# Attention, retention and gated feed-forward block over 1024 tokens in float32

A Trainium2 kernel in Tile, and a series of changes to it. Each change is traced through the code, then its result is given.

The kernel runs one layer on transposed activations held as [128, 512] tiles, 70 of which share tag `u` in SBUF. Most large products split each operand into a high and a low float32r part and add three matmuls per block. The output and feed-forward products use seven-product schemes whose partial results accumulate in PSUM banks from `pj` and `pa`, four slots each. A list `steps` drives the later phases: each step runs its due low halves, the prefetches in `at`, the matmuls, the evacuation, the statistics in `post`, the `late0` and `late1` items and the delayed work in `held`. Tile derives the semaphores from the reads and writes, and slots pass on when the last access to a tile is done.

## The inputs

The reference program's inputs, by name, type and shape:

~~~text
x: float32 [1, 1024, 1024]
norm_mix: float32 [1, 1024]
w_in: float32 [1, 1024, 5888]
att_sinks: float32 [1, 8]
ret_gn_gain: float32 [1, 1024]
w_att_o: float32 [1, 512, 1024]
w_ret_o: float32 [1, 1024, 1024]
w_out: float32 [1, 1024, 1024]
norm_ffn: float32 [1, 1024]
w_gate: float32 [1, 1024, 2816]
w_up: float32 [1, 1024, 2816]
w_down: float32 [1, 2816, 1024]
final_norm: float32 [1024]
~~~

## The kernel

This version passes the check below. Parts that the changes do not touch are left out, as marked.

~~~python
from contextlib import ExitStack
import numpy as np
import concourse.bass as bass
import concourse.tile as tile
from concourse import mybir
from concourse.masks import make_identity
from concourse._compat import with_exitstack
F32 = mybir.dt.float32
F32R = mybir.dt.float32r
AF = mybir.ActivationFunctionType
ALU = mybir.AluOpType
P = 128
S = 1024
D = 1024
FF = 2816
KD = D // P
NH = 2
HT = S // NH
NB = S // P
NF = FF // P
EPS = 1e-6
@with_exitstack
def trunk(ctx, tc, xT, gmix, gffn, ggn, gfin, sinks, w_in, w_rv, w_att_o, w_ret_o, w_out,
# ... lines 24 to 26 left out
    U_AK, U_AV, U_AQ, U_GR, U_GA, U_RQ, U_RK, U_RG = 0, 1, 2, 6, 14, 22, 26, 30
    const = ctx.enter_context(tc.tile_pool(name="const", bufs=1))
    sm = ctx.enter_context(tc.tile_pool(name="sm", bufs=3))
    up = ctx.enter_context(tc.tile_pool(name="up", bufs=NSLOT))
    wst = ExitStack()
    wp = wst.enter_context(tc.tile_pool(name="wp", bufs=4))
    dr = ctx.enter_context(tc.tile_pool(name="dr", bufs=1, space=bass.MemoryType.DRAM))
    pj = ctx.enter_context(tc.tile_pool(name="pj", bufs=4, space=bass.MemoryType.PSUM))
    pa = ctx.enter_context(tc.tile_pool(name="pa", bufs=4, space=bass.MemoryType.PSUM))
    def ut(name, dt=F32):
        return up.tile([P, HT], dt, tag="u", name=name)
    def bank(name):
        return pj.tile([P, 512], F32, tag="pj", name=name)
    def abank(name):
        return pa.tile([P, 512], F32, tag="pa", name=name)
    def cload(src, name, pool=None, dt=F32):
        t = (pool or const).tile(list(src.shape), dt, name=name)
        nc.gpsimd.dma_start(t, src)
        return t
    gmix_s = const.tile([P, KD], F32, name="gmix_s")
    nc.scalar.dma_start(gmix_s, gmix)
    ident = const.tile([P, P], F32, name="ident")
    make_identity(nc, ident)
    ones = const.tile([P, 1], F32, name="ones")
    nc.gpsimd.memset(ones, 1.0)
    mhalf = const.tile([P, 4], F32, name="mhalf")
    nc.gpsimd.memset(mhalf, -0.5)
    d_m1 = dr.tile([KD, NH, P, HT], F32, name="d_m1")
    d_gr = dr.tile([KD, NH, P, HT], F32, name="d_gr")
    d_on = dr.tile([KD, NH, P, HT], F32, name="d_on")
    d_x2 = dr.tile([KD, NH, P, HT], F32, name="d_x2")
    d_X = dr.tile([7, NF // 2, P, HT], F32, name="d_X")
    d_M = dr.tile([7, KD // 2, P, HT], F32, name="d_M")
    d_WS = dr.tile([KD // 2, 4, P, KD // 2 * P], F32, name="d_WS")
    d_S = dr.tile([2, KD // 2, P, NF // 2 * P], F32, name="d_S")
    def low(out, raw, hi, eng=None):
        (eng or nc.vector).tensor_tensor(out=out, in0=raw, in1=hi.bitcast(F32), op=ALU.subtract)
    def split(raw, hi, lo, eng=None):
        nc.scalar.copy(out=hi, in_=raw)
        low(lo, raw, hi, eng)
    def wpart(w, a, b=1024, eng=None):
        hi, lo, raw, src = w
        c = slice(a, min(b, src.shape[1]))
        nc.sync.dma_start(raw[:, c], src[:, c])
        split(raw[:, c], hi[:, c], lo[:, c], eng)
    def wload(src, name, defer=False):
# ... lines 73 to 75 left out
        raw = wp.tile([P, 1024], F32, tag="raw", name=name + "_r", bufs=2)
        hi = wp.tile([P, 1024], F32R, tag="whi", name=name + "_h")
        lo = wp.tile([P, 1024], F32R, tag="wlo", name=name + "_l")
# ... lines 79 to 82 left out
    def mm3(ps, wh, wl, xh, xl, start, stop):
        nc.tensor.matmul(ps, lhsT=wh, rhs=xh, start=start, stop=False)
        nc.tensor.matmul(ps, lhsT=wh, rhs=xl, start=False, stop=False)
        nc.tensor.matmul(ps, lhsT=wl, rhs=xh, start=False, stop=stop)
# ... lines 87 to 94 left out
    def gained(src, g, name):
        hi = ut(name + "_h", F32R)
        lo = ut(name + "_l", F32R)
        nc.scalar.activation(hi, src, AF.Copy, scale=g)
        nc.vector.scalar_tensor_tensor(out=lo, in0=src, scalar=g, in1=hi.bitcast(F32), op0=ALU.mult, op1=ALU.subtract)
        return hi, lo
    def square_acc(acc, src, first, name):
        if first:
            nc.scalar.activation(acc, src, AF.Square)
        else:
            sq = ut(name)[:, :src.shape[1]]
            nc.scalar.activation(sq, src, AF.Square)
            nc.gpsimd.tensor_tensor(out=acc, in0=acc, in1=sq, op=ALU.add)
    between = []
    def tick():
        if between:
            between.pop(0)()
    def rstd_mms(accs, n, name, bank=bank):
        pss = bank(name + "_s")
        return pss, [lambda t=t, a=a, acc=acc: nc.tensor.matmul(
            pss[:, t:t + 1], lhsT=acc[:, t * P:(t + 1) * P], rhs=ones, start=a == 0, stop=a == len(accs) - 1,
            skip_group_check=True) for t in range(n // P) for a, acc in enumerate(accs)]
    def rstd_sum(accs, n, name, r=None, bank=bank):
        pss, mms = rstd_mms(accs, n, name, bank)
        for f in mms:
            f()
        return rstd_end(pss, n, name, r)
    def rstd_end(pss, n, name, r=None):
        nb = n // P
        if r is None:
            r = sm.tile([P, 4], F32, tag="rstd", name=name + "_r")[:, :nb]
        nc.vector.tensor_scalar(out=r, in0=pss[:, :nb], scalar1=1.0 / D, scalar2=EPS, op0=ALU.mult, op1=ALU.add)
        nc.gpsimd.tensor_tensor(out=r, in0=r, in1=mhalf[:, :nb], op=ALU.pow)
        return r
    def rstd_bcast(r, n, name, bank=bank):
        nb = n // P
        psb = bank(name + "_b")
        for t in range(nb):
            nc.tensor.matmul(psb[:, t * P:(t + 1) * P], lhsT=r[:, t:t + 1].broadcast_to([P, P]), rhs=ident,
                             start=True, stop=True)
        return psb[:, :n]
    xv = xT.rearrange("(k p) (h c) -> k h p c", p=P, h=NH)
    ov = outT.rearrange("(k p) c -> k p c", p=P)
    wz = const.tile([P, 256], mybir.dt.bfloat16, name="wz")
# ... lines 139 to 143 left out
    bc1 = [wp.tile([P, HT], F32, name=f"bc1{a}", bufs=1) for a in range(NH)]
    rn = const.tile([P, NB], F32, name="rn")
# ... lines 146 to 150 left out
    def xload(k, half):
        t = ut(f"x{k}{half}")
        lastx[0] = nc.sync.dma_start(t, xv[k, half])
        xs[k][half] = t
        hT[k][half] = gained(t, gmix_s[:, k:k + 1], f"z{k}{half}")
    def kv_step(ps, w, k, half):
        c = slice(k * P, (k + 1) * P)
        xh, xl = hT[k][half]
        mm3(ps, w[0][:, c], w[1][:, c], xh, xl, k == 0, k == KD - 1)
    W = {}
# ... lines 161 to 163 left out
    for half in range(NH):
        pk_.append(bank(f"ak_p{half}"))
        pv_.append(abank(f"av_p{half}"))
        for k in range(KD):
            xload(k, half)
# ... lines 169 to 178 left out
            else:
                kv_step(pv_[half], wv, k, half)
                if k == 5:
                    rr = [rstd_sum([accs[0]], HT, "rs10", rn[:, 0:4], abank)]
        if half == 0:
            kv_step(pv_[half], wv, KD - 2, half)
            kv_step(pv_[half], wv, KD - 1, half)
        if half == 1:
# ... lines 187 to 189 left out
            region.close()
        acc = ut(f"ssq{half}")
        for k in range(KD):
            square_acc(acc, xs[k][half], k == 0, f"sq{k}{half}")
        accs.append(acc)
    gffn_s = cload(gffn, "gffn_s")
    ggn_s = cload(ggn, "ggn_s")
# ... lines 197 to 199 left out
    def times_rstd(out, ps, half, scale=None):
        if scale is None:
            nc.vector.tensor_tensor(out=out, in0=ps, in1=bc1[half], op=ALU.mult)
        else:
            nc.vector.scalar_tensor_tensor(out=out, in0=ps, scalar=scale, in1=bc1[half], op0=ALU.mult, op1=ALU.mult)
    SG = {}
    def store(dst, t):
        nc.scalar.dma_start(dst, t)
# ... lines 208 to 215 left out
    with tc.tile_pool(name="kp", bufs=1) as kp:
        mask_s = cload(c_mask, "mask_s", kp, mybir.dt.int32)
        mT_s = cload(c_mT, "mT_s", kp)
        KH = [kp.tile([P, S], F32R, name=f"KH{g}") for g in range(2)]
        KL = [kp.tile([P, S], F32R, name=f"KL{g}") for g in range(2)]
        vT = []
        def kv_evac(half):
            hs = slice(half * HT, (half + 1) * HT)
            for g in range(2):
                r = slice(64 * g, 64 * g + 64)
                kd = ut(f"kd{g}{half}")
                ro = slice(64 * (1 - g), 64 * (1 - g) + 64)
                nc.vector.tensor_tensor(out=kd[r], in0=pk_[half][r], in1=bc1[half][r], op=ALU.mult)
                nc.scalar.copy(out=kd[ro], in_=kd[r])
                split(kd, KH[g][:, hs], KL[g][:, hs])
            t = ut(f"avT{half}")
            times_rstd(t, pv_[half], half)
            return t
        def v_prep(t, half):
            ps = abank(f"vn_p{half}")
            for b in range(4):
                nc.tensor.transpose(ps[:, b * P:(b + 1) * P], t[:, b * P:(b + 1) * P], ident)
# ... lines 238 to 241 left out
        Q = {}
        B = {}
# ... lines 244 to 252 left out
        def q_evac(i, half, ps):
# ... lines 254 to 256 left out
            for g in range(2):
                a = slice(64 * g, 64 * g + 64)
                o = slice(64 * (1 - g), 64 * (1 - g) + 64)
                qq = ut(f"Q{i}{half}{g}", F32R)
                nc.scalar.copy(out=qq[a], in_=t[a])
                low(qq[o], t[a], qq[a])
                q.append(qq)
            Q[i, half] = q
        def q_chunk(i, half):
            q_evac(i, half, q_mm(i, half))
# ... lines 267 to 273 left out
        U = {}
        def s1(i, half, n2):
            if n2 == 0:
                U[i, half] = [sm.tile([P, 8], F32, tag=tg, name=f"{tg}{i}{half}") for tg in ("mx", "sums")] + [[]]
# ... lines 278 to 280 left out
            for m in range(2):
                nn = 2 * n2 + m
                n = 4 * half + nn
                ps = abank(f"sc{i}{n}")
                lo = P if n == 0 else 0
                for g in range(2):
                    ks = slice((n - 1) * P + lo, (n + 1) * P)
                    o = ps[:, g * 256 + lo:(g + 1) * 256]
                    lq = q[g][:, nn * P:(nn + 1) * P]
                    nc.tensor.matmul(o, lhsT=lq, rhs=KH[g][:, ks], start=True, stop=False)
                    nc.tensor.matmul(o, lhsT=lq, rhs=KL[g][:, ks], start=False, stop=True)
                pv = ps.rearrange("p (g b j) -> p g b j", g=2, b=2)
                sv = st[:, m * 256:(m + 1) * 256]
                s3 = sv.rearrange("p (g j) -> p g j", g=2)
                nc.scalar.copy(out=s3, in_=pv[:, :, 1, :])
                if n > 0:
                    nc.vector.copy_predicated(s3, mask_s.rearrange("p (g j) -> p g j", g=2), pv[:, :, 0, :])
                bt = B[i][:, 256:] if n == 0 else B[i][:, :256]
                for g in range(2):
                    c = slice(g * P, (g + 1) * P)
                    nc.vector.tensor_tensor_reduce(
                        out=sv[:, c], in0=sv[:, c], in1=bt[:, c], scale=1.0,
                        scalar=sink_s[:, 4 * g + i:4 * g + i + 1], op0=ALU.add, op1=ALU.max,
                        accum_out=mx[:, 2 * nn + g:2 * nn + g + 1])
            sts.append(st)
            js = slice(4 * n2, 4 * n2 + 4)
            nm = sm.tile([P, 4], F32, tag="nm", name=f"nm{i}{half}{n2}")
            es = sm.tile([P, 4], F32, tag="es", name=f"es{i}{half}{n2}")
# ... lines 309 to 324 left out
        PM = {}
        def s2(i, half, n2):
            pt = abank(f"pt{i}{half}{n2}")
            for c in range(4):
                cs = slice(c * P, (c + 1) * P)
# ... lines 330 to 341 left out
        def s3(i, half, n2):
            if n2 == 0:
                att[i][half] = ut(f"ath{i}{half}", F32R), ut(f"atl{i}{half}", F32R)
            ah, al = att[i][half]
            po = abank(f"po{i}{half}{n2}")
            for m in range(2):
                n = 4 * half + 2 * n2 + m
# ... lines 349 to 369 left out
        def fill(n=1):
            for _ in range(n):
                fills.pop(0)()
        def bc_store(half, r):
            nc.scalar.copy(out=bc1[half], in_=rstd_bcast(r, HT, f"rs1{half}", abank))
        bc_store(0, rr[0])
        pq = q_mm(0, 0)
        vt0 = kv_evac(0)
        q_evac(0, 0, pq)
        pq = q_mm(0, 1)
        r = rstd_sum([accs[1]], HT, "rs11", rn[:, 4:8], abank)
        fill()
        bc_store(1, r)
        vt1 = kv_evac(1)
        q_evac(0, 1, pq)
        after.close()
        units = [(i, h, n2) for i in range(4) for h in range(NH) for n2 in range(2)]
        for u in range(len(units) + 2):
            if u < len(units):
                s1(*units[u])
            if u == 0:
                fill()
                v_prep(vt0, 0)
            if u == 2:
                v_prep(vt1, 1)
            if 0 <= u - 1 < len(units):
                fill()
                s2(*units[u - 1])
            if u == 0 or (0 <= u - 2 < len(units)):
                if u % 2 == 0:
                    fill()
            if 0 <= u - 2 < len(units):
                s3(*units[u - 2])
        NGA = 8 - len(fills)
    rp = wst.enter_context(tc.tile_pool(name="rp", bufs=1))
    dt_s = cload(c_dt, "dt_s", rp)
    dq_s = cload(c_dq, "dq_s", rp)
    def weight_sums(m):
        a21, a22, a11, a12 = [ut(f"ws{m}{i}") for i in range(4)]
        for i, t in enumerate((a21, a22, a11, a12)):
            nc.sync.dma_start(t, w_out[m, :, i * 512:(i + 1) * 512])
        for i, (o, a, b) in enumerate(((a22, a21, a22), (a21, a21, a11), (a11, a22, a11), (a12, a11, a12))):
            nc.vector.tensor_tensor(out=o, in0=a, in1=b, op=ALU.add)
            store(d_WS[m, (0, 2, 1, 3)[i]], o)
# ... lines 414 to 426 left out
    RT = {}
    KSC = float(np.float32(128.0) ** np.float32(-0.5))
# ... lines 429 to 458 left out
    def r4(t):
        return t.rearrange("p (c i) -> p c i", c=4)
    def r1(h, half):
        qT, kT = RT["q", h, half], RT["k", h, half]
        pk = abank(f"pk{h}{half}")
        ps = abank(f"rs{h}{half}")
        for c in range(4):
            cs = slice(c * P, (c + 1) * P)
# ... lines 467 to 481 left out
    def vch(h, c):
        vh, vl = RT["v", h, c // 2]
        cs = slice((c % 2) * 256, (c % 2 + 1) * 256)
        return vh[:, cs], vl[:, cs]
    def r2a(h, half):
        kh, kl = RT["kn", h, half]
        for c2 in range(2):
            pst = abank(f"rst{h}{half}{c2}")
            cs_ = [c for c in (4 * half + 2 * c2, 4 * half + 2 * c2 + 1) if c < NB - 1]
            for c in cs_:
                cs = slice((c % 4) * P, (c % 4 + 1) * P)
                mm3(pst[:, (c % 2) * 256:(c % 2 + 1) * 256], kh[:, cs], kl[:, cs], *vch(h, c), True, True)
            for c in cs_:
                dst = pst[:, (c % 2) * 256:(c % 2 + 1) * 256]
                new = rp.tile([P, 256], F32, tag="state", name=f"state{h}{c}", bufs=2)
# ... lines 497 to 502 left out
                shl = rp.tile([P, 512], F32R, tag="shl", name=f"shl{h}{c}", bufs=5)
                split(new, shl[:, :256], shl[:, 256:])
                RT["sh", h, c + 1] = shl
    def r2b(h, half):
# ... lines 507 to 509 left out
        for c2 in range(2):
            pso = abank(f"ro{h}{half}{c2}")
            y = ut(f"y{h}{half}{c2}")
            mv = sm.tile([P, 2, 2], F32, tag="mv", name=f"mv{h}{half}{c2}")
            for cc in range(2):
# ... lines 515 to 518 left out
                if c > 0:
                    st = RT["sh", h, c]
                    mm3(o, qh[:, cs], ql[:, cs], st[:, :256], st[:, 256:], False, True)
            for cc in range(2):
                o = pso[:, cc * 256:(cc + 1) * 256]
                bst = sm.tile([P, 6], F32, tag="bst", name=f"bst{h}{half}{c2}{cc}")
                nc.vector.bn_stats(out=bst, in_=o)
                nc.vector.bn_aggr(out=mv[:, cc], in_=bst)
            rs = sm.tile([P, 2], F32, tag="rs2", name=f"rs2{h}{half}{c2}")
# ... lines 528 to 535 left out
    def r3(h, half):
        ys = RT["y", h, half]
        for f in range(2):
            pt = abank(f"yt{h}{half}{f}")
            for c in range(4):
                nc.tensor.transpose(pt[:, c * P:(c + 1) * P],
# ... lines 542 to 559 left out
    def proj_chunks(h):
        c = [lambda w=w, hf=hf: rqk_chunk(h, hf, w) for w in ("q", "k") for hf in range(NH)]
        return c + [lambda c2=c2: rv_chunk(h, c2) for c2 in range(4)]
# ... lines 563 to 585 left out
    hn = [[None, None] for _ in range(KD)]
    bc2 = [ut(f"bc2{half}") for half in range(NH)]
    accs2 = [[], []]
    x2t = [[None, None] for _ in range(KD)]
    QN = ["b11", "b21", "t2", "t3", "t4", "t1", "b22"]
    STAGES = list(zip((1, 2, 6, 7, 4, 5, 3), QN))
    held, now, lowq = [], [0], []
    MG, MW, MT = {}, {}, {}
    def m_load(b, half):
        sg = ut(f"sgr{b}{half}")
        m1 = ut(f"m1r{b}{half}")
        nc.sync.dma_start(sg, d_gr[b, half])
        nc.sync.dma_start(m1, d_m1[b, half])
        MG[b, half] = sg, m1
    def m_gate(b, half):
        nc.scalar.activation(MG[b, half][0], MG[b, half][0], AF.Sigmoid)
    def m_raw(b):
        MW[b] = fraw(w_ret_o[b].rearrange("p k c -> p (k c)"), f"wro{b}_r")
    def m_cut(b):
        MW[b] = [fsplit(MW[b][:, c:c + 512], f"wro{b}{c}") for c in (0, 512)]
# ... lines 606 to 621 left out
        def two(t1):
            t2, t4 = names(2), get(1, 0)
            nc.vector.tensor_tensor(out=t2, in0=get(1, 1), in1=t1, op=ALU.add)
            nc.vector.tensor_tensor(out=t4, in0=t4, in1=t2, op=ALU.subtract)
            put("t2", t2, 2)
            put("t4", t4, 2)
        return one, two
    def m_keep(j):
        return lambda q, t, d: held.append((now[0] + d - 1, lambda: store(d_M[QN.index(q), j], t)))
    def m_evac(b, half):
        sg, m1 = MG.pop((b, half))
        nc.vector.tensor_tensor(out=sg, in0=MT[b, half], in1=sg, op=ALU.mult)
        nc.vector.tensor_tensor(out=m1, in0=m1, in1=sg, op=ALU.add)
        MT[b, half] = m1
        j = b // 2
        if (b % 2, half) != (0, 1):
            m_keep(j)({(0, 0): "b11", (1, 0): "b21", (1, 1): "b22"}[b % 2, half], m1, 1)
        if b % 2 and half:
            one, two = four_sums(lambda r, c: MT[2 * j + r, c], m_keep(j), lambda i: ut(f"m{i}s{j}"))
            two(one())
    MX = {q: [None] * (KD // 2) for q in QN}
    MR, OW, OB, N2 = {}, {}, {}, {}
    def ox_load(q, j):
        if (q, j) == ("b11", KD // 2 - 1):
            MR[q, j] = MT[KD - 2, 0]
            return
        t = ut(f"mr{q}{j}")
        nc.sync.dma_start(t, d_M[QN.index(q), j])
        MR[q, j] = t
    def ox_hi(q, j):
        hl = ut(f"M{q}{j}h", F32R), ut(f"M{q}{j}l", F32R)
        nc.scalar.copy(out=hl[0], in_=MR[q, j])
        MX[q][j] = hl
    def ox_lo(q, j):
        low(MX[q][j][1], MR.pop((q, j)), MX[q][j][0])
    def ow_raw(k, m):
        c = lambda i: w_out[m, :, i * 512:(i + 1) * 512]
        src = {1: lambda: c(2), 2: lambda: c(3), 4: lambda: c(1), 5: lambda: d_WS[m, 0], 6: lambda: d_WS[m, 1],
               7: lambda: d_WS[m, 2], 3: lambda: d_WS[m, 3]}[k]()
        t = fr.tile([P, 1024], F32, tag="fraw", name=f"or{k}{m}", bufs=4)[:, :512]
        nc.sync.dma_start(t, src)
        OW[k, m] = t
    def ow_cut(k, m):
        OW[k, m] = fsplit(OW[k, m], f"ow{k}{m}")
    def o_mm(k, q, m):
        b = {2: 1, 3: 5}.get(k, k)
        if k not in (2, 3):
            OB[b, m] = (bank if b in (1, 5) else abank)(f"o{b}_{m}")
        product(OB[b, m], OW[k, m], MX[q], k not in (2, 3), True)
    def o_x(b, half):
        t = ut(f"x2{b}{half}")
        nc.sync.dma_start(t, xv[b, half])
        x2t[b][half] = t
    def o_done(b, half, last):
        t = x2t[b][half]
        held.append((now[0] + 1, lambda: store(d_x2[b, half], t)))
        held.append((now[0] + 1, lambda: o_square(b, half, last)))
    def o_square(b, half, last):
        t, acc = x2t[b][half], accs2[half]
        if last or not acc:
            acc.append(ut(f"ssq2{b}{half}"))
            nc.scalar.activation(acc[-1], t, AF.Square)
        else:
            square_acc(acc[0], t, False, f"sq2{b}{half}")
    def o_evac(k, m):
        tt = nc.vector.tensor_tensor
        ps = OB[{2: 1, 3: 5}.get(k, k), m]
        x11, x12, x21, x22 = [x2t[2 * m + r][c] for r in range(2) for c in range(NH)]
        if k == 1:
            N2[m] = ut(f"on{m}")
            nc.scalar.copy(out=N2[m], in_=ps)
        elif k == 2:
            tt(out=x11, in0=ps, in1=x11, op=ALU.add)
            o_done(2 * m, 0, False)
        elif k == 6:
            tt(out=N2[m], in0=ps, in1=N2[m], op=ALU.subtract)
            tt(out=x12, in0=x12, in1=N2[m], op=ALU.subtract)
        elif k == 7:
            tt(out=N2[m], in0=ps, in1=N2[m], op=ALU.add)
            tt(out=x21, in0=x21, in1=N2[m], op=ALU.add)
            tt(out=x22, in0=x22, in1=N2[m], op=ALU.add)
        elif k == 4:
            tt(out=x21, in0=ps, in1=x21, op=ALU.add)
            o_done(2 * m + 1, 0, False)
        elif k == 5:
            tt(out=x22, in0=x22, in1=ps, op=ALU.subtract)
            o_done(2 * m + 1, 1, False)
        else:
            tt(out=x12, in0=ps, in1=x12, op=ALU.add)
            o_done(2 * m, 1, m == 3)
    def normed(b, half):
        t = x2t[b][half]
        nc.vector.scalar_tensor_tensor(out=t, in0=t, scalar=gf_[:, b:b + 1], in1=bc2[half],
                                       op0=ALU.mult, op1=ALU.mult)
        hn[b][half] = t
    def bc2_store(half, r):
        nc.scalar.copy(out=bc2[half], in_=rstd_bcast(r, HT, f"rs2{half}", abank))
    NJ = KD // 2
    X7 = {q: [None] * NJ for q in ("b11", "b21", "b22", "t1", "t2", "t3", "t4")}
    def xhi(q, j, t):
        hl = ut(f"X{q}{j}h", F32R), ut(f"X{q}{j}l", F32R)
        nc.scalar.copy(out=hl[0], in_=t)
        X7[q][j] = hl
    def xlo(q, j, t):
        low(X7[q][j][1], t, X7[q][j][0])
    fst = ExitStack()
    fr = fw = fx = None
    NFILL, LEAD = 8, 6
    def wt(name):
        return fx.tile([P, HT], F32, tag="wt", name=name, bufs=NWT)
    def fraw(src, name):
        t = fr.tile([P, 1024], F32, tag="fraw", name=name, bufs=4)
        nc.sync.dma_start(t, src)
        return t
    def fsplit(src, name):
        n = src.shape[1]
        hi = fw.tile([P, 512], F32R, tag="fwh", name=name + "_h", bufs=8)[:, :n]
        lo = fw.tile([P, 512], F32R, tag="fwl", name=name + "_l", bufs=8)[:, :n]
        nc.scalar.copy(out=hi, in_=src)
        lowq.append(lambda: low(lo, src, hi))
        return hi, lo
    def lows():
        for f in lowq:
            f()
        lowq.clear()
    def fsum(a, b, name):
        t = fr.tile([P, 512], F32, tag="fsum", name=name, bufs=4)
        nc.vector.tensor_tensor(out=t, in0=a, in1=b, op=ALU.add)
        return t
    E = mybir.EngineType
# ... lines 752 to 754 left out
    def ahead(k, f):
        at.setdefault(max(k, 0), []).append(f)
    def open_pools():
        nonlocal fr, fw, fx
        wst.close()
        fx = fst.enter_context(tc.tile_pool(name="fx", bufs=1, reuse_waits="tile"))
        fr = fst.enter_context(tc.tile_pool(name="fr", bufs=1, reuse_waits="tile"))
        fw = fst.enter_context(tc.tile_pool(name="fw", bufs=1, reuse_waits="tile"))
    NOEVAC = lambda: None
# ... lines 764 to 768 left out
            ahead(k - 3, lambda b=b, half=half: m_load(b, half))
            ahead(k - 1, lambda b=b, half=half: m_gate(b, half))
            if half == 0 and b > 2:
                ahead(k - 4, lambda b=b: m_raw(b))
                ahead(k - 3, lambda b=b: m_cut(b))
            steps.append([lambda b=b, half=half: m_mm(b, half), lambda b=b, half=half: m_evac(b, half)])
    def first():
        open_pools()
        for b in (1, 2):
            m_raw(b)
        for b in (1, 2):
            m_cut(b)
        lows()
        m_evac(0, 0)
        m_evac(0, 1)
    steps[0][1], steps[1][1] = NOEVAC, first
    NM0 = len(steps)
    for si, (k, q) in enumerate(STAGES):
        for m in range(4):
            t = len(steps)
            r = max(t - LEAD - 2, NM0 - 3 + (t - NM0) // 2)
            ahead(r, lambda a=(k, m): ow_raw(*a))
            ahead(max(t - LEAD, r + 1), lambda a=(k, m): ow_cut(*a))
            if si == 0:
                ahead(NM0 - 3 + m // 3, lambda a=(q, m): ox_load(*a))
                ahead(NM0 - 2 + m // 3, lambda a=(q, m): ox_hi(*a))
                ahead(NM0 - 2 + m // 3, lambda a=(q, m): ox_lo(*a))
            if si + 1 < len(STAGES):
                nq = STAGES[si + 1][1]
                ahead(t - 3, lambda a=(nq, m): ox_load(*a))
                ahead(t - 1, lambda a=(nq, m): ox_hi(*a))
                ahead(t, lambda a=(nq, m): ox_lo(*a))
            for b, half in {2: [(0, 0)], 6: [(0, 1)], 7: [(1, 0), (1, 1)]}.get(k, []):
                ahead(t - 2, lambda b=2 * m + b, half=half: o_x(b, half))
            steps.append((lambda a=(k, q, m): o_mm(*a), lambda a=(k, m): o_evac(*a)))
    NWO = len(steps)
    def product(ps, w, xs, start, stop):
        for j, (xh, xl) in enumerate(xs):
            c = slice(j * P, (j + 1) * P)
            for i, (a, x) in enumerate(((0, xh), (0, xl), (1, xh))):
                nc.tensor.matmul(ps, lhsT=w[a][:, c], rhs=x, start=start and j == 0 and i == 0,
                                 stop=stop and j == len(xs) - 1 and i == 2, skip_group_check=True)
                tick()
    A21, A22 = slice(0, 512), slice(512, 1024)
    A11, A12 = A21, A22
    SIL, AT = {}, {}
    def keep(q, p, t, d):
        held.append((now[0] + d, lambda: store(d_X[QN.index(q), p], t)))
    def again(p):
        t = ut(f"a0{p}")
        nc.sync.dma_start(t, d_X[0, p])
        AT[p, 0, 0] = t
    def token_sums(p, i):
        if i == 0:
            AT[p] = four_sums(lambda r, c: AT[p, r, c], lambda q, t, d: keep(q, p, t, d), lambda i: wt(f"a{i}{p}"))
            AT[p, "t1"] = AT[p][0]()
        else:
            AT[p][1](AT[p, "t1"])
    class Unit:
        def __init__(self, src, name, p, gate):
            self.src, self.name, self.p, self.gate, self.s = src, name, p, gate, {}
        def raw(self, key):
            c = slice(0, 1024) if key[:2] == "ra" else slice(1024, 2048)
            self.s[key] = fraw(self.src[:, c], f"{self.name}_{key}")
        def cut(self, key, src):
            self.s[key] = fsplit(src, f"{self.name}_{key}")
        def add(self, key, a, b):
            self.s[key] = fsum(a, b, f"{self.name}_{key}")
        def done(self, r, c, t):
            if self.gate:
                s = ut(f"fs{self.p}{r}{c}") if (r, c) == (0, 0) else t
                nc.scalar.activation(s, t, AF.Silu)
                SIL[self.p, r, c] = s
            else:
                s = SIL.pop((self.p, r, c))
                nc.vector.tensor_tensor(out=s, in0=t, in1=s, op=ALU.mult)
                AT[self.p, r, c] = s
                if (r, c) == (1, 1) and 2 * self.p < NFILL:
                    held.append((now[0], lambda: again(self.p)))
                if (r, c) != (0, 1):
                    keep({(0, 0): "b11", (1, 1): "b22", (1, 0): "b21"}[r, c], self.p, s, 3)
                else:
                    for i in range(2):
                        held.append((now[0] + 1 + i, lambda i=i: token_sums(self.p, i)))
        def mm(self, k):
            s, n = self.s, self.name
            get = {1: bank, 6: abank, 7: abank, 5: bank, 4: abank}.get(k)
            b = {2: 1, 3: 5}.get(k, k)
            if get:
                s["b", k] = get(f"{n}_{k}")
            w, q = {1: ("a11", "b11"), 2: ("a12", "b21"), 3: ("w4", "b22"), 4: ("a22", "t4"), 5: ("w1", "t1"),
                    6: ("w2", "t2"), 7: ("w3", "t3")}[k]
            product(s["b", b], s[w], X7[q], k not in (2, 3), True)
        def evac(self, k):
            s, n = self.s, self.name
            tt = nc.vector.tensor_tensor
            if k == 1:
                s["p1"] = (wt if self in units[:3] else ut)(n + "_p1")
                nc.scalar.copy(out=s["p1"], in_=s["b", 1])
            elif k == 2:
                self.done(0, 0, s["b", 1])
            elif k == 6:
                s["n"] = s["p1"]
                tt(out=s["n"], in0=s["b", 6], in1=s["p1"], op=ALU.subtract)
            elif k == 7:
                s["m"] = wt(n + "_m")
                tt(out=s["m"], in0=s["n"], in1=s["b", 7], op=ALU.add)
            else:
                r, c = {5: (1, 1), 4: (1, 0), 3: (0, 1)}[k]
                t = ut(f"{n}_c{k}")
                if k == 5:
                    tt(out=t, in0=s["m"], in1=s["b", 5], op=ALU.subtract)
                elif k == 4:
                    tt(out=t, in0=s["m"], in1=s["b", 4], op=ALU.add)
                else:
                    tt(out=t, in0=s["b", 5], in1=s["n"], op=ALU.subtract)
                self.done(r, c, t)
# ... lines 886 to 901 left out
        def sums(self, k, rb):
# ... lines 903 to 909 left out
            else:
                self.add("s4", s["s2"], s[rb][:, A12])
    units = [Unit(w[p], f"f{k}{p}", p, k == "g") for p in range(NF // 2) for w, k in ((w_gate, "g"), (w_up, "u"))]
    fsteps = []
    for i in range(NFILL):
        fsteps.append((units[i], 1))
        if i > 0:
            fsteps.append((units[i - 1], 2))
    fsteps.append((units[NFILL - 1], 2))
    for i, u in enumerate(units):
        fsteps += [(u, k) for k in ((6, 7, 5, 4, 3) if i < NFILL else (1, 6, 2, 7, 5, 4, 3))]
    for k, (u, q) in enumerate(fsteps, NWO):
        steps.append((lambda u=u, q=q: u.mm(q), lambda u=u, q=q: u.evac(q)))
        full = u not in units[:NFILL]
        rb = "rb" if full else "rc"
        if q == 1:
            ahead(k - LEAD - 3, lambda u=u: u.raw("rb"))
            if full:
                ahead(k - LEAD - 2, lambda u=u: u.raw("ra"))
                for d, i in ((1, 1), (0, 2), (-1, 3), (-3, 4)):
                    ahead(k - LEAD - d, lambda u=u, i=i: u.sums(i, "rb"))
        if q == 6 and not full:
            ahead(k - LEAD - 4, lambda u=u: u.raw("ra"))
            ahead(k - LEAD - 3, lambda u=u: u.raw("rc"))
            for d, i in ((2, 1), (1, 2), (0, 3), (-2, 4)):
                ahead(k - LEAD - d, lambda u=u, i=i: u.sums(i, "rc"))
        ahead(k - LEAD, lambda u=u, q=q, rb=rb: u.prep(q, "rb" if q in (1, 2) else rb))
    class Items:
        def __init__(self):
            self.l, self.due, self.i = [], [], 0
        def add(self, f):
            self.l.append(f)
        def split(self, q, j, t, d=2):
            n = len(self.l)
            self.due += [(n + d - 1, lambda: xhi(q, j, t())), (n + d + 1, lambda: xlo(q, j, t()))]
        def take(self, n):
            for _ in range(n):
                for f in [f for i, f in self.due if i <= self.i]:
                    f()
                self.due = [(i, f) for i, f in self.due if i > self.i]
                if self.l:
                    self.l.pop(0)()
                self.i += 1
    def tt2(out, name, a, b, op):
        out[0] = ut(name) if name else a()
        nc.vector.tensor_tensor(out=out[0], in0=a(), in1=b(), op=op)
    late0, late1 = Items(), Items()
    for b in range(KD):
        late0.add(lambda b=b: normed(b, 0))
        late0.split("b21" if b % 2 else "b11", b // 2, lambda b=b: hn[b][0])
    T = [[[None] for _ in range(5)] for _ in range(NJ)]
    for j in range(NJ):
# ... lines 962 to 980 left out
    NG, NM = NF // 2, KD // 2
    PIECES = [range(0, 4), range(4, 8), range(8, 11)]
    ND = len(steps)
    XD = {q: [None] * NG for q in QN}
    XR, DW, DB, SB = {}, {}, {}, {}
# ... lines 986 to 988 left out
    def x_load(q, j):
        if (q, j) == ("b11", NG - 1):
            XR[q, j] = AT[j, 0, 0]
            return
        t = ut(f"r{q}{j}")
        nc.sync.dma_start(t, d_X[QN.index(q), j])
        XR[q, j] = t
    def x_hi(q, j):
        hl = ut(f"D{q}{j}h", F32R), ut(f"D{q}{j}l", F32R)
        nc.scalar.copy(out=hl[0], in_=XR[q, j])
        XD[q][j] = hl
    def x_lo(q, j):
        low(XD[q][j][1], XR.pop((q, j)), XD[q][j][0])
    def dw_raw(k, m, pc):
# ... lines 1003 to 1005 left out
        a = fr.tile([P, 1024], F32, tag="fraw", name=f"dr{k}{m}{pc}", bufs=4)
# ... lines 1007 to 1011 left out
    def dw_sum(k, m, pc):
        r = DW[k, m, pc]
        c = slice(PIECES[pc][0] * P, (PIECES[pc][-1] + 1) * P)
        for i in range(1, len(r)):
            t = fr.tile([P, 512], F32, tag="fsum", name=f"dt{k}{m}{pc}{i}", bufs=4)[:, :len(PIECES[pc]) * P]
            nc.vector.tensor_tensor(out=t, in0=r[0], in1=r[i], op=ALU.add)
            r[0] = t
            if k == 6:
                held.append((now[0] + 1, lambda t=t: store(d_S[1, m, :, c], t)))
    def s1_raw(m, pc):
        js = PIECES[pc]
        n = len(js) * P
        c = slice(js[0] * P, js[0] * P + n)
        a = fr.tile([P, 1024], F32, tag="fraw", name=f"ds{m}{pc}", bufs=4)
# ... lines 1026 to 1028 left out
    def s1_sum(m, pc):
        a, n, c = DW.pop(("s1", m, pc))
        t = a[:, :n]
        nc.vector.tensor_tensor(out=t, in0=a[:, :n], in1=a[:, 512:512 + n], op=ALU.add)
        held.append((now[0] + 1, lambda: store(d_S[0, m, :, c], t)))
    def dw_cut(k, m, pc):
        r = DW.pop((k, m, pc))[0]
        SB[k, m, pc] = fsplit(r, f"dw{k}{m}{pc}")
    def d_mm(k, q, m, pc, cs):
        b = {2: 1, 3: 5}.get(k, k)
        if pc == 0 and k not in (2, 3):
            DB[b, m] = (bank if b in (1, 5) else abank)(f"d{b}_{m}")
        xs_ = [(h[:, cs], l[:, cs]) for h, l in (XD[q][j] for j in PIECES[pc])]
        product(DB[b, m][:, cs], SB[k, m, pc], xs_, pc == 0 and k not in (2, 3), pc == 2)
    def x2load(b, half):
        t = ut(f"y{b}{half}")
        nc.sync.dma_start(t, d_x2[b, half])
        x2[b][half] = t
    N_, acc3 = {}, [None, None]
    def d_square(t, half):
        if acc3[half] is None:
            acc3[half] = ut(f"ssq3{half}")
            square_acc(acc3[half], t, True, "")
        else:
            square_acc(acc3[half], t, False, f"sq3{half}")
    def later_square(t, half):
        held.append((now[0] + 1, lambda: d_square(t, half)))
    def d_evac(k, m, cs):
        tt = nc.vector.tensor_tensor
        ps = DB[{2: 1, 3: 5}.get(k, k), m]
        x11, x12, x21, x22 = x2[2 * m][0], x2[2 * m][1], x2[2 * m + 1][0], x2[2 * m + 1][1]
        if k == 1:
            N_[m] = ut(f"dn{m}")
            nc.scalar.copy(out=N_[m], in_=ps)
        elif k == 2:
            tt(out=x11, in0=ps, in1=x11, op=ALU.add)
            later_square(x11, 0)
        elif k == 6:
            tt(out=N_[m], in0=ps, in1=N_[m], op=ALU.subtract)
            tt(out=x12, in0=x12, in1=N_[m], op=ALU.subtract)
        elif k == 7:
            tt(out=N_[m], in0=ps, in1=N_[m], op=ALU.add)
            tt(out=x21, in0=x21, in1=N_[m], op=ALU.add)
            tt(out=x22, in0=x22, in1=N_[m], op=ALU.add)
        elif k == 4:
            tt(out=x21, in0=ps, in1=x21, op=ALU.add)
            later_square(x21, 0)
        elif k == 5:
            tt(out=x22, in0=x22, in1=ps, op=ALU.subtract)
            later_square(x22, 1)
        else:
            tt(out=x12[:, cs], in0=ps[:, cs], in1=x12[:, cs], op=ALU.add)
            if cs == FULL:
                later_square(x12, 1)
            else:
                sq = ut(f"sq3l{m}{cs.start}")[:, :256]
                nc.scalar.activation(sq, x12[:, cs], AF.Square)
                sq3.setdefault(cs.start, []).append(sq)
    FULL, LOW, HIGH = slice(0, HT), slice(0, 256), slice(256, HT)
    sq3 = {}
    for si, (k, q) in enumerate(STAGES):
        runs = [(m, FULL) for m in range(NM)]
        if k == 3:
            runs = [(0, FULL), (1, FULL), (2, LOW), (3, LOW), (2, HIGH), (3, HIGH)]
        for ri, (m, cs) in enumerate(runs):
            for pc in range(3):
                t = len(steps)
                i = 3 * ri + pc
                if cs != HIGH:
                    ahead(t - LEAD - 2, lambda a=(k, m, pc): dw_raw(*a))
                    ahead(t - LEAD - 1, lambda a=(k, m, pc): dw_sum(*a))
                    ahead(t - LEAD, lambda a=(k, m, pc): dw_cut(*a))
                if si + 1 < len(STAGES) and i < NG:
                    nq = STAGES[si + 1][1]
# ... lines 1103 to 1113 left out
    for j in range(NG):
        ahead(ND - 6 + j // 3, lambda j=j: x_load("b11", j))
        ahead(ND - 5 + j // 3, lambda j=j: x_hi("b11", j))
        ahead(ND - 4 + j // 3, lambda j=j: x_lo("b11", j))
    def finish(psb, half, cs, bs, post=held):
        n = cs.stop - cs.start
        o = ut(f"o{bs[0]}{half}{cs.start}").rearrange("p (b c) -> p b c", c=n)
# ... lines 1121 to 1126 left out
        else:
            post.append((now[0] + 1, f))
    def out_dma(eng, o, half, cs, bs):
        step = bs[1] - bs[0] if len(bs) > 1 else 1
        c0 = half * HT + cs.start
        eng.dma_start(ov[bs[0]:bs[-1] + 1:step, :, c0:c0 + cs.stop - cs.start].rearrange("b p c -> p b c"), o[:, :len(bs)])
    pre, post = {}, {}
    def stats(k, accs, n, name, use, bank=bank, gap=1):
        box = []
        def q():
            box.append(rstd_mms(accs(), n, name, bank))
            between.extend(box[0][1])
        def e():
            while between:
                tick()
            box.append(rstd_end(box[0][0], n, name))
        pre.setdefault(k, []).append(q)
        post.setdefault(k, []).append(e)
        post.setdefault(k + gap, []).append(lambda: use(box[1]))
    stats(NM0 + 22, lambda: accs2[0], HT, "rs20", lambda r: bc2_store(0, r), abank)
    stats(NWO + 2, lambda: accs2[1], HT, "rs21", lambda r: bc2_store(1, r), abank)
    fin = []
    def fin_half0(r):
        psb = rstd_bcast(r, HT, "rs30", abank)
        fin.extend([lambda b=b: finish(psb, 0, FULL, [b]) for b in range(KD)])
    def fin_low(r):
        psb = rstd_bcast(r, 256, "rs31", abank)
        fin.extend([lambda b=b: finish(psb, 1, LOW, [b, b + 2]) for b in (0, 1, 4, 5)])
    NL = len(steps)
    K4 = ND + 5 * 12
    stats(K4 + 3, lambda: [acc3[0]], HT, "rs30", fin_half0, abank)
    stats(NL - 5, lambda: [acc3[1][:, LOW]] + sq3[0], 256, "rs31", fin_low, abank)
    for k, (mm, evac) in enumerate(steps):
        now[0] = k
        lows()
        for f in at.get(k, []):
            f()
        for f in pre.get(k, []):
            f()
        mm()
        evac()
        for f in post.get(k, []):
            f()
        if k >= NM0 + 23:
            late0.take(4)
        if k >= NWO + 3:
            late1.take(3)
        if fin and (k >= NL - 4 or k % 2):
            fin.pop(0)()
        due = [f for d, f in held if d <= k]
        held[:] = [(d, f) for d, f in held if d > k]
        for f in due:
            f()
    n = 256
    ys = {}
    for b in (3, 5, 7):
        y = ut(f"fy{b}")[:, :n]
        nc.scalar.activation(y, x2[b][1][:, HIGH], AF.Copy, scale=gfin_s[:, b:b + 1])
        ys[b] = y
    nb = n // P
    sqs = [acc3[1][:, HIGH]] + sq3[256]
    pss = [abank(f"rs3l{t}") for t in range(nb)]
    r = sm.tile([P, 4], F32, tag="rstd", name="rs3l_r")[:, :nb]
    for a, acc in enumerate(sqs):
        for t in range(nb):
            nc.tensor.matmul(pss[t][:, :1], lhsT=acc[:, t * P:(t + 1) * P], rhs=ones,
                             start=a == 0, stop=a == len(sqs) - 1)
    for t in range(nb):
# ... lines 1195 to 1197 left out
    for f in fin:
        f()
    for _, f in held:
        f()
    psb = rstd_bcast(r, n, "rs3l", abank)
    rb = ut("rb3")[:, :n]
    nc.scalar.copy(out=rb, in_=psb)
    finish(psb, 1, HIGH, [0, 2], None)
    finish(psb, 1, HIGH, [4, 6], None)
# ... lines 1207 to 1214 left out
NSLOT = 70
NWT = 4
# ... lines 1217 to 1240 left out
def _units(w, cols):
    k = w.shape[0] // P
    n = w.shape[1] // cols
    return w.reshape(k, P, n, cols).transpose(2, 1, 0, 3)
def _quads(w):
    k, n = w.shape[0] // (2 * P), w.shape[1] // (2 * P)
    q = w.reshape(k, 2, P, n, 2, P).transpose(3, 2, 4, 1, 0, 5)[:, :, ::-1]
    return q.reshape(n, P, 4 * k * P)
def _half_units(w, cols):
    u = _units(w, cols)
    n, _, k, _ = u.shape
    return u.reshape(n, P, 2, k // 2, cols).transpose(0, 2, 1, 3, 4)
def _layout(i):
    f = {k: np.asarray(v) for k, v in i.items()}
    W = f["w_in"][0]
# ... lines 1256 to 1278 left out
def kernel(**inputs):
    import concourse.bacc as bacc
    from concourse.bass_utils import run_bass_kernel_spmd
    nc = bacc.Bacc("TRN2", target_bir_lowering=False, num_devices=1)
    arrays, args = {}, []
    for name, a in _layout(inputs).items():
        a = np.ascontiguousarray(a)
        arrays[f"in_{name}_dram"] = a
        args.append(nc.dram_tensor(f"in_{name}_dram", a.shape, mybir.dt.from_np(a.dtype), kind="ExternalInput").ap())
    out = nc.dram_tensor("out_0_dram", (D, S), F32, kind="ExternalOutput").ap()
# ... lines 1289 to 1294 left out
~~~

## The check

Each version is built for the chip and then run in the instruction-level simulator with its race detector on. The run must end, and the outputs must be finite and agree with the reference within bounds. A version can fail by a data race (a PSUM bank conflict among them), a semaphore race, a deadlock, NaN or inf, wrong values, a read of memory that it has not written, or a refusal by the build. The simulator fills memory that was never written with NaN and refuses most reads of bytes that still belong to an earlier tile. Tile gives a tile its slot at its first write; tiles of one tag take their slots in the order in which the code first writes them, while other ready work may be reordered; a deadlock over slots is found when the kernel is built.

## Change 1, to the kernel above

~~~diff
--- before.py
+++ after.py
@@ -708,14 +708,14 @@
             o_done(2 * m + 1, 1, False)
         else:
             tt(out=x12, in0=ps, in1=x12, op=ALU.add)
-            o_done(2 * m, 1, m == 3)
+            o_done(2 * m, 1, False)
     def normed(b, half):
         t = x2t[b][half]
         nc.vector.scalar_tensor_tensor(out=t, in0=t, scalar=gf_[:, b:b + 1], in1=bc2[half],
                                        op0=ALU.mult, op1=ALU.mult)
         hn[b][half] = t
     def bc2_store(half, r):
-        nc.scalar.copy(out=bc2[half], in_=rstd_bcast(r, HT, f"rs2{half}", abank))
+        nc.scalar.copy(out=bc2[half], in_=rstd_bcast(r, HT, f"rs2{half}"))
     NJ = KD // 2
     X7 = {q: [None] * NJ for q in ("b11", "b21", "b22", "t1", "t2", "t3", "t4")}
     def xhi(q, j, t):
@@ -863,7 +863,7 @@
             s, n = self.s, self.name
             tt = nc.vector.tensor_tensor
             if k == 1:
-                s["p1"] = (wt if self in units[:3] else ut)(n + "_p1")
+                s["p1"] = ut(n + "_p1")
                 nc.scalar.copy(out=s["p1"], in_=s["b", 1])
             elif k == 2:
                 self.done(0, 0, s["b", 1])
@@ -1143,8 +1143,8 @@
         pre.setdefault(k, []).append(q)
         post.setdefault(k, []).append(e)
         post.setdefault(k + gap, []).append(lambda: use(box[1]))
-    stats(NM0 + 22, lambda: accs2[0], HT, "rs20", lambda r: bc2_store(0, r), abank)
-    stats(NWO + 2, lambda: accs2[1], HT, "rs21", lambda r: bc2_store(1, r), abank)
+    stats(NM0 + 22, lambda: accs2[0], HT, "rs20", lambda r: bc2_store(0, r))
+    stats(NWO + 2, lambda: accs2[1], HT, "rs21", lambda r: bc2_store(1, r))
     fin = []
     def fin_half0(r):
         psb = rstd_bcast(r, HT, "rs30", abank)
@@ -1168,7 +1168,7 @@
         for f in post.get(k, []):
             f()
         if k >= NM0 + 23:
-            late0.take(4)
+            late0.take(3)
         if k >= NWO + 3:
             late1.take(3)
         if fin and (k >= NL - 4 or k % 2):
~~~

The change adds half 1's last square into `accs2[1][0]`, moves the `rs20`/`rs21` sums and broadcasts from `abank` to `bank`, draws every `p1` from `ut`, and has `late0` take three items a step. Two things are to be checked: whether the `rs20` broadcast can get a `pj` slot beside the `o5_` banks, and whether `late0` makes its `X7` entries before their readers.

`STAGES` runs product 5 for `m` = 0 to 3 at steps `NM0 + 20` to `NM0 + 23`, and product 3 adds into the same banks at `NM0 + 24` to `NM0 + 27`. `o_mm` takes `o5_0` to `o5_3` from `bank`, whose tag `pj` has 4 slots; each is last read by `o_evac(3, m)`. At `NM0 + 22` the sum `rs20_s` fits beside `o5_0`, `o5_1` and `o5_2`; `rstd_end` reads it there and `o5_3` takes its slot. After the evacuation of `NM0 + 23`, `bc2_store(0, r)` asks for `rs20_b`, a fifth tile.

The first slot to return needs `o_evac(3, 0)`, hence the matmuls of `o_mm(3, "b22", 0)`. Those stand behind the broadcast on TensorE, whose matmuls `tc.manual_schedule(engines={mybir.EngineType.PE})` keeps in code order. The broadcast waits for products that wait behind it.

In `late0`, item `b` is `normed(b, 0)`, with `xhi` at `b + 2` and `xlo` at `b + 4`. At three a step the last of these, index 11, falls in `NM0 + 26`, ahead of the first reader at `NWO` = `NM0 + 28`. Whatever the lines left out do with `T`, the `pj` circle stops the build.

Verdict: it deadlocks.

Result: the version deadlocked.

~~~text
DeadlockException: Deadlock detected!
Tile fg2_rb_7760 (needed by I-7761, InstDMACopy from kernel.py::734) is waiting for a slot of tag 'fraw' of pool 'fr' (bufs=4); all of that tag's slots are held by fg0_rb_7538, fg1_rb_7621, fu0_rb_7568, fu1_rb_7688.
Tile rs20_b_7668 (needed by I-7669, InstMatmult from kernel.py::133) is waiting for a slot of tag 'pj' of pool 'pj' (bufs=4); all of that tag's slots are held by o5_0_7570, o5_1_7596, o5_2_7624, o5_3_7654.
If the tiles on a line above must be live at the same time, raise bufs= for their tag or give some of them another tag.
  line 1289, in kernel: with tile.TileContext(nc) as tc:
~~~

## Change 2, to the kernel above

~~~diff
--- before.py
+++ after.py
@@ -675,9 +675,7 @@
     def o_done(b, half, last):
         t = x2t[b][half]
         held.append((now[0] + 1, lambda: store(d_x2[b, half], t)))
-        held.append((now[0] + 1, lambda: o_square(b, half, last)))
-    def o_square(b, half, last):
-        t, acc = x2t[b][half], accs2[half]
+        acc = accs2[half]
         if last or not acc:
             acc.append(ut(f"ssq2{b}{half}"))
             nc.scalar.activation(acc[-1], t, AF.Square)
@@ -702,7 +700,7 @@
             tt(out=x22, in0=x22, in1=N2[m], op=ALU.add)
         elif k == 4:
             tt(out=x21, in0=ps, in1=x21, op=ALU.add)
-            o_done(2 * m + 1, 0, False)
+            o_done(2 * m + 1, 0, m > 1)
         elif k == 5:
             tt(out=x22, in0=x22, in1=ps, op=ALU.subtract)
             o_done(2 * m + 1, 1, False)
~~~

The change squares each finished tile inside `o_done` instead of through `held`, and gives half 0's last two odd blocks separate `ssq2` tiles in `accs2[0]`. Two things are to be checked: whether the `u` slots suffice, in the new order of first writes, for the longer `accs2[0]`, and whether the `rs20` sum covers every tile of `accs2[0]` after its last write.

`accs2[0]` gets its first tile at `NM0 + 4` and gains `ssq250` and `ssq270` at `NM0 + 18` and `NM0 + 19`. In step `NM0 + 19` tag `u` holds 16 `x2t` tiles, 16 tiles of the `MX` pairs for `t4` and `t1`, 1 of the first `b22` pair, 4 `mr` loads and 3 sums: 40 of `NSLOT = 70`. By `NM0 + 22` the eight `t4` tiles have given way to the rest of `b22`. Half 1 keeps `m == 3` and has two sums as it had. Each square now follows its own evacuation, so its first write waits for nothing later.

`stats(NM0 + 22, ...)` evaluates `accs2[0]` in `pre`, three steps after the last square. Three tiles times four columns make 12 matmuls in `between`, and `product` ticks 4 × 3 = 12 times in that step; Tile orders each matmul after the write of its tile. `rstd_mms` loops `a` inside `t`, so a column's group is complete before the next `start`, which clears written bits and not data (the Trainium skill, "PSUM — Partial Sum Buffer"). `normed` overwrites the `x2t` tiles, which the squares read, only from `NM0 + 23`.

Verdict: it passes the check.

Result: the version passed the check.

## Change 3, to the kernel above

~~~diff
--- before.py
+++ after.py
@@ -702,20 +702,20 @@
             tt(out=x22, in0=x22, in1=N2[m], op=ALU.add)
         elif k == 4:
             tt(out=x21, in0=ps, in1=x21, op=ALU.add)
-            o_done(2 * m + 1, 0, False)
+            o_done(2 * m + 1, 0, m > 1)
         elif k == 5:
             tt(out=x22, in0=x22, in1=ps, op=ALU.subtract)
             o_done(2 * m + 1, 1, False)
         else:
             tt(out=x12, in0=ps, in1=x12, op=ALU.add)
-            o_done(2 * m, 1, m == 3)
+            o_done(2 * m, 1, m > 1)
     def normed(b, half):
         t = x2t[b][half]
         nc.vector.scalar_tensor_tensor(out=t, in0=t, scalar=gf_[:, b:b + 1], in1=bc2[half],
                                        op0=ALU.mult, op1=ALU.mult)
         hn[b][half] = t
     def bc2_store(half, r):
-        nc.scalar.copy(out=bc2[half], in_=rstd_bcast(r, HT, f"rs2{half}", abank))
+        nc.scalar.copy(out=bc2[half], in_=rstd_bcast(r, HT, f"rs2{half}"))
     NJ = KD // 2
     X7 = {q: [None] * NJ for q in ("b11", "b21", "b22", "t1", "t2", "t3", "t4")}
     def xhi(q, j, t):
@@ -863,7 +863,7 @@
             s, n = self.s, self.name
             tt = nc.vector.tensor_tensor
             if k == 1:
-                s["p1"] = (wt if self in units[:3] else ut)(n + "_p1")
+                s["p1"] = ut(n + "_p1")
                 nc.scalar.copy(out=s["p1"], in_=s["b", 1])
             elif k == 2:
                 self.done(0, 0, s["b", 1])
@@ -1167,9 +1167,9 @@
         evac()
         for f in post.get(k, []):
             f()
-        if k >= NM0 + 23:
-            late0.take(4)
-        if k >= NWO + 3:
+        if k >= NM0 + 22:
+            late0.take(3)
+        if k >= NWO + 2:
             late1.take(3)
         if fin and (k >= NL - 4 or k % 2):
             fin.pop(0)()
~~~

The change adds separate `ssq2` tiles, broadcasts `rs20`/`rs21` through `bank`, draws every `p1` from `ut`, and starts `late0` and `late1` one step earlier at three items a step. Two things are to be checked: whether the `rs20` broadcast can get a `pj` slot beside the `o5_` banks, and whether `bc2_store` writes `bc2[half]` before the first `normed` of that half reads it.

The stage of product 5 opens `o5_0`, `o5_1`, `o5_2` and `o5_3` at steps `NM0 + 20` to `NM0 + 23`, one slot of `pj` each, and `pj` has `bufs=4`. Product 3 adds into the same four tiles at `NM0 + 24` to `NM0 + 27`, and `o_evac(3, m)` is the last reader of each. The `stats` lines keep `abank` for the sums, and `use` fires after the evacuation of `NM0 + 23`. There `bc2_store` asks `bank` for `rs20_b` while all 4 slots are taken.

A slot returns only after `o_mm(3, "b22", 0)` and its evacuation. `tc.manual_schedule(engines={mybir.EngineType.PE})` keeps TensorE's matmuls in code order, and the matmuls of `rstd_bcast` come before those of `o_mm(3, "b22", 0)`. So the broadcast waits on a slot, the product waits behind the broadcast, and the slot waits on the product.

`late0.take(3)` now runs first at `NM0 + 22`: `normed(0, 0)`, `normed(1, 0)` and `normed(2, 0)` read `bc2[0]` one step before `bc2_store(0, r)` writes it. That is a second fault, a read of an unwritten tile. The slot circle is found while the kernel is built, before any instruction runs.

Verdict: it deadlocks.

Result: the version deadlocked.

~~~text
DeadlockException: Deadlock detected!
Tile fg2_rb_7772 (needed by I-7773, InstDMACopy from kernel.py::734) is waiting for a slot of tag 'fraw' of pool 'fr' (bufs=4); all of that tag's slots are held by fg0_rb_7538, fg1_rb_7619, fu0_rb_7567, fu1_rb_7708.
Tile rs20_b_7680 (needed by I-7681, InstMatmult from kernel.py::133) is waiting for a slot of tag 'pj' of pool 'pj' (bufs=4); all of that tag's slots are held by o5_0_7569, o5_1_7594, o5_2_7622, o5_3_7666.
If the tiles on a line above must be live at the same time, raise bufs= for their tag or give some of them another tag.
  line 1289, in kernel: with tile.TileContext(nc) as tc:
~~~

## Change 4, to the kernel above

~~~diff
--- before.py
+++ after.py
@@ -1079,7 +1079,7 @@
         else:
             tt(out=x12[:, cs], in0=ps[:, cs], in1=x12[:, cs], op=ALU.add)
             if cs == FULL:
-                later_square(x12, 1)
+                d_square(x12, 1)
             else:
                 sq = ut(f"sq3l{m}{cs.start}")[:, :256]
                 nc.scalar.activation(sq, x12[:, cs], AF.Square)
@@ -1143,8 +1143,8 @@
         pre.setdefault(k, []).append(q)
         post.setdefault(k, []).append(e)
         post.setdefault(k + gap, []).append(lambda: use(box[1]))
-    stats(NM0 + 22, lambda: accs2[0], HT, "rs20", lambda r: bc2_store(0, r), abank)
-    stats(NWO + 2, lambda: accs2[1], HT, "rs21", lambda r: bc2_store(1, r), abank)
+    stats(NM0 + 21, lambda: accs2[0], HT, "rs20", lambda r: bc2_store(0, r))
+    stats(NWO + 1, lambda: accs2[1], HT, "rs21", lambda r: bc2_store(1, r))
     fin = []
     def fin_half0(r):
         psb = rstd_bcast(r, HT, "rs30", abank)
~~~

The change squares the full-width `x12` at once through `d_square`, and runs the `rs20` and `rs21` statistics one step earlier with their sums in `bank`. Two things are to be checked: whether every square of `accs2[0]` and `accs2[1]` is accumulated before the earlier `rstd_mms` reads it, and whether the `pj` slots suffice for `rs20_s` and `rs21_s` beside the open `o5_` and unit banks.

The last square into `accs2[0]` belongs to `o_evac(4, 3)` at `NM0 + 19`; `o_done` holds it for `NM0 + 20`, where the loop over `due` runs it at the end of the step. `pre` of `NM0 + 21` comes after that, and only there does `accs()` read the list. For half 1, `o_evac(3, 3)` runs at `NM0 + 27` = `NWO - 1`, its square at the end of step `NWO`, and `rstd_mms` in `pre` of `NWO + 1`. `bc2_store` follows at `NM0 + 22` and `NWO + 2`, one step before `late0` and `late1` start.

At `NM0 + 21` tag `pj` holds `o5_0`, `o5_1` and `rs20_s`. `rstd_end` reads `rs20_s` in that step, `o5_2` takes the fourth slot, and `o5_3` takes the one given back. `bc2_store` still draws from `abank`, idle since `o4_3` was read at `NM0 + 19`. The `o5_` tiles are all read by `NWO - 1`, so at `NWO + 1` only `fg0_1`, `fu0_1` and `rs21_s` are open: three of four.

The immediate `d_square(x12, 1)` reads `x12` right after the `tt` that writes it, a dependence Tile tracks.

Verdict: it passes the check.

Result: the version passed the check.

## Change 5, to the kernel above

~~~diff
--- before.py
+++ after.py
@@ -708,7 +708,7 @@
             o_done(2 * m + 1, 1, False)
         else:
             tt(out=x12, in0=ps, in1=x12, op=ALU.add)
-            o_done(2 * m, 1, m == 3)
+            o_done(2 * m, 1, False)
     def normed(b, half):
         t = x2t[b][half]
         nc.vector.scalar_tensor_tensor(out=t, in0=t, scalar=gf_[:, b:b + 1], in1=bc2[half],
@@ -726,7 +726,7 @@
         low(X7[q][j][1], t, X7[q][j][0])
     fst = ExitStack()
     fr = fw = fx = None
-    NFILL, LEAD = 8, 6
+    NFILL, LEAD = 9, 6
     def wt(name):
         return fx.tile([P, HT], F32, tag="wt", name=name, bufs=NWT)
     def fraw(src, name):
@@ -863,7 +863,7 @@
             s, n = self.s, self.name
             tt = nc.vector.tensor_tensor
             if k == 1:
-                s["p1"] = (wt if self in units[:3] else ut)(n + "_p1")
+                s["p1"] = ut(n + "_p1")
                 nc.scalar.copy(out=s["p1"], in_=s["b", 1])
             elif k == 2:
                 self.done(0, 0, s["b", 1])
@@ -1143,8 +1143,8 @@
         pre.setdefault(k, []).append(q)
         post.setdefault(k, []).append(e)
         post.setdefault(k + gap, []).append(lambda: use(box[1]))
-    stats(NM0 + 22, lambda: accs2[0], HT, "rs20", lambda r: bc2_store(0, r), abank)
-    stats(NWO + 2, lambda: accs2[1], HT, "rs21", lambda r: bc2_store(1, r), abank)
+    stats(NM0 + 22, lambda: accs2[0], HT, "rs20", lambda r: bc2_store(0, r))
+    stats(NWO + 2, lambda: accs2[1], HT, "rs21", lambda r: bc2_store(1, r))
     fin = []
     def fin_half0(r):
         psb = rstd_bcast(r, HT, "rs30", abank)
@@ -1168,7 +1168,7 @@
         for f in post.get(k, []):
             f()
         if k >= NM0 + 23:
-            late0.take(4)
+            late0.take(3)
         if k >= NWO + 3:
             late1.take(3)
         if fin and (k >= NL - 4 or k % 2):
~~~

The change raises `NFILL` to 9, folds half 1's last square into `accs2[1][0]`, moves the `rs20`/`rs21` sums to `bank`, draws every `p1` from `ut`, and slows `late0` to three items. Two things are to be checked: whether the `rs20` sum can get a `pj` slot, and whether each `again(p)` load of `d_X[0, p]` follows its `keep` store.

`bc2_store` is untouched by the diff and still ends in `abank))`, so `rs20_b` takes a `pa` slot; only the sums `rs20_s` and `rs21_s` move to `pj`. At `NM0 + 22` that tag holds `o5_0`, `o5_1`, `rs20_s` and `o5_2`, and `o5_3` takes the slot of `rs20_s` once `rstd_end` has read it. `pa` is free of `o4_3` since `NM0 + 19`. The slots suffice.

`units` alternates gate and up, so `NFILL` = 9 puts `units[8]`, the gate of `p` = 4, in the fill and leaves `units[9]`, its up unit, to run `(1, 6, 2, 7, 5, 4, 3)` from a step s. Product 2 ends at s + 2, where `done(0, 0, ...)` calls `keep("b11", 4, s, 3)`: the store of `d_X[0, 4]` is due at s + 5. Product 5 ends at s + 4. There `2 * self.p < NFILL` reads 8 < 9, and `again(4)` is held for `now[0]`, so it runs at the end of s + 4.

The load thus precedes the only store of that block. It fetches 128 × 512 never-written elements, NaN in the simulator, replaces the good `AT[4, 0, 0]` and feeds `token_sums`.

Verdict: it produces NaN or inf.

Result: the version produced NaN or inf.

~~~text
NonfiniteError: d_X_92 has 65536 nan elements, 100%
~~~

## Change 6, to the kernel above

~~~diff
--- before.py
+++ after.py
@@ -715,7 +715,7 @@
                                        op0=ALU.mult, op1=ALU.mult)
         hn[b][half] = t
     def bc2_store(half, r):
-        nc.scalar.copy(out=bc2[half], in_=rstd_bcast(r, HT, f"rs2{half}", abank))
+        nc.scalar.copy(out=bc2[half], in_=rstd_bcast(r, HT, f"rs2{half}"))
     NJ = KD // 2
     X7 = {q: [None] * NJ for q in ("b11", "b21", "b22", "t1", "t2", "t3", "t4")}
     def xhi(q, j, t):
~~~

The change makes `bc2_store` take the PSUM tile for its broadcast from `bank` instead of `abank`, leaving the sums in `abank`. Two things are to be checked: whether `rs20_b` can get a `pj` slot while the `o5_` tiles are open, without blocking the work that frees them, and whether `rs21_b` can get one beside the open `bank` tiles of the first units.

`rs20_s` stays in `abank`, so up to `NM0 + 23` the only tiles opened in `pj` by this phase's late steps are `o5_0`, `o5_1`, `o5_2` and `o5_3`, one at each of `NM0 + 20` to `NM0 + 23`. None is finished by its own stage: `b = {2: 1, 3: 5}.get(k, k)` makes product 3 add into it at `NM0 + 24` to `NM0 + 27`, and `o_evac(3, m)` is its last reader. `bc2_store(0, r)` runs in `post` of `NM0 + 23` and asks `bank` for `rs20_b` as a fifth tile of four slots.

The earliest release is that of `o5_0`, after the matmuls of `o_mm(3, "b22", 0)` and the VectorE add that reads them. In the code those matmuls follow the four of `rstd_bcast`, and `tc.manual_schedule(engines={mybir.EngineType.PE})` keeps TensorE's matmuls in that order. The broadcast holds TensorE while it waits for a slot, and the slot waits for TensorE.

`rs21_b` would come in `post` of `NWO + 3`. `fg0_1` has then been read by `done(0, 0, ...)` at `NWO + 2`, and `fu0_1` and `fg1_1` are open, so it would be the third of four. The circle at `rs20_b` leaves no schedule.

Verdict: it deadlocks.

Result: the version deadlocked.

~~~text
DeadlockException: Deadlock detected!
Tile fg2_rb_7766 (needed by I-7767, InstDMACopy from kernel.py::734) is waiting for a slot of tag 'fraw' of pool 'fr' (bufs=4); all of that tag's slots are held by fg0_rb_7538, fg1_rb_7621, fu0_rb_7568, fu1_rb_7692.
Tile rs20_b_7668 (needed by I-7669, InstMatmult from kernel.py::133) is waiting for a slot of tag 'pj' of pool 'pj' (bufs=4); all of that tag's slots are held by o5_0_7570, o5_1_7596, o5_2_7624, o5_3_7654.
If the tiles on a line above must be live at the same time, raise bufs= for their tag or give some of them another tag.
  line 1289, in kernel: with tile.TileContext(nc) as tc:
~~~
